# A change to a kernel

A Trainium2 kernel in Tile. Each change is traced through the code before it is run; then its result is given, and at the end why.

## The inputs

From the reference program:

~~~python
D_MODEL = 1024
BATCH = 1
SEQ = 256
DEPTH = 2
GRID_W = 64
CTX_LEN = 256
BRANCH_W = 512
N_BRANCH = 3
ML_HEADS = 4
ML_DH = 128
ML_W = ML_HEADS * ML_DH
ML_CHUNK = 64
ML_CONV = 3
DF_HEADS = 4
DF_DQK = 64
DF_DV = 128
DF_W = DF_HEADS * DF_DV
DF_QBLOCK = 128
ROPE_BASE = 10000.0
NA_HEADS = 8
NA_DH = 64
NA_W = NA_HEADS * NA_DH
NA_KH = 8
NA_KW = 16
NA_KBW = 2 * NA_KW
D_FF = 2816
EPS = 1e-6
IN_SIZES = (ML_W, ML_W, ML_W, ML_W, 4 * ML_HEADS,
            2 * DF_HEADS * DF_DQK, 2 * DF_HEADS * DF_DQK, DF_W,
            NA_W, NA_W, NA_W,
            N_BRANCH * D_MODEL)
D_IN = sum(IN_SIZES)
kernel_name = "hybrid_mlstm_diffattn_natten_macaron_dit"
_drawn_inputs = setup_inputs
def setup_inputs(seed: int = 0) -> dict:
    key = jax.random.key(seed)
    ks = jax.random.split(key, 24)
    D = D_MODEL
    def nrm(k, shape, s):
        return jax.random.normal(k, shape, jnp.float32) * s
    ib = nrm(ks[12], (DEPTH, 2, 1, ML_HEADS), 0.1)
    fb = 3.0 + 3.0 * jax.random.uniform(ks[13], (DEPTH, 2, 1, ML_HEADS), jnp.float32)
    return {
        'x': nrm(ks[0], (BATCH, SEQ, D), 1.0),
        'c': nrm(ks[1], (BATCH, D), 1.0),
        'ctx': nrm(ks[2], (BATCH, CTX_LEN, D), 1.0),
        'c_ctx': nrm(ks[3], (D,), 1.0),
        'w_ada': nrm(ks[4], (DEPTH, D, 9 * D), D ** -0.5),
        'b_ada': nrm(ks[5], (DEPTH, 9 * D), 0.02),
        'norm_g': 1.0 + nrm(ks[6], (DEPTH, 3, D), 0.05),
        'ffn_w1': nrm(ks[7], (DEPTH, 2, D, 2 * D_FF), D ** -0.5),
        'ffn_w2': nrm(ks[8], (DEPTH, 2, D_FF, D), D_FF ** -0.5),
        'w_in': nrm(ks[9], (DEPTH, D, D_IN), D ** -0.5),
        'ml_conv_w': nrm(ks[10], (DEPTH, ML_CONV, 2 * ML_W), ML_CONV ** -0.5),
        'ml_conv_b': nrm(ks[11], (DEPTH, 2 * ML_W), 0.02),
        'ml_gate_b': jnp.concatenate([ib, fb], axis=2).reshape(DEPTH, 4 * ML_HEADS),
        'ml_norm_g': 1.0 + nrm(ks[14], (DEPTH, ML_W), 0.05),
        'df_lambda': nrm(ks[15], (DEPTH, 4, DF_DQK), 0.1),
        'df_norm_g': 1.0 + nrm(ks[16], (DEPTH, DF_W), 0.05),
        'na_rel_bias': nrm(ks[17], (DEPTH, NA_HEADS, 2 * NA_KH - 1, 2 * NA_KW - 1), 0.1),
        'w_branch': nrm(ks[18], (DEPTH, N_BRANCH, BRANCH_W, D), BRANCH_W ** -0.5),
        'w_out': nrm(ks[19], (DEPTH, D, D), D ** -0.5),
        'final_g': 1.0 + nrm(ks[20], (D,), 0.05),
    }
def setup_inputs(seed=0):
    import zlib
    import numpy as np
    out = dict(_drawn_inputs(seed))
    spreads = {}
    factors = {'ml_conv_b': 8.0,
     'ml_norm_g': 4.601,
     'df_lambda': 8.0,
     'df_norm_g': 3.489,
     'na_rel_bias': 8.0}
    for name, (base, spread) in spreads.items():
        noise = np.random.default_rng([zlib.crc32(name.encode()), seed]).standard_normal(out[name].shape)
        drawn = base * np.exp(spread * noise) if base else spread * noise
        out[name] = __import__('jax').numpy.asarray(drawn.astype(out[name].dtype))
    for name, factor in factors.items():
        out[name] = (out[name] * factor).astype(out[name].dtype)
    return out
~~~

## The kernel

This version passes the check below.

~~~python
import math
from contextlib import ExitStack
import numpy as np
import concourse.bass as bass
import concourse.tile as tile
from concourse import mybir
from concourse._compat import with_exitstack
F32 = mybir.dt.float32
F32R = mybir.dt.float32r
AF = mybir.ActivationFunctionType
ALU = mybir.AluOpType
AX = mybir.AxisListType
P = 128
D = 1024
KC = D // P
L = 2
FF = 2816
NF = FF // P
NCTX = 256
NLAT = 256
T = NCTX + NLAT
NT = T // P
EPS = 1e-6
HML = 4
HDF = 4
HNA = 8
SLICES = (slice(0, NCTX), slice(NCTX, T))
W2CUT = (0, 8, 15, 22)
TILE_G = 52
MASKED = -1.0e30
class Beside:
    def __init__(self):
        self.now = []
    def add(self, gen, steps, ticks):
        self.now.append([gen, steps / max(ticks, 1), 0.0])
    def tick(self):
        for e in list(self.now):
            e[2] += e[1]
            while e[2] >= 1.0:
                e[2] -= 1.0
                if next(e[0], "end") == "end":
                    self.now.remove(e)
                    break
    def drain(self, gen=None):
        for e in list(self.now):
            if gen is None or e[0] is gen:
                for _ in e[0]:
                    pass
                self.now.remove(e)
@with_exitstack
def tile_backbone(ctx: ExitStack, tc: tile.TileContext, I, out: bass.AP):
    nc = tc.nc
    mm = nc.tensor.matmul
    ctx.enter_context(tc.manual_schedule(engines={mybir.EngineType.PE}))
    cp = ctx.enter_context(tc.tile_pool(name="cp", bufs=1))
    wp = ctx.enter_context(tc.tile_pool(name="wp", bufs=3))
    hp = ctx.enter_context(tc.tile_pool(name="hp", bufs=1))
    np_ = ctx.enter_context(tc.tile_pool(name="np", bufs=2))
    ps = ctx.enter_context(tc.tile_pool(name="ps", bufs=8, space=bass.MemoryType.PSUM))
    beside = Beside()
    tick = beside.tick
    def psum():
        return ps.tile([P, 512], F32, tag="p", name="p")
    def const(name, shape, eng=None):
        t = cp.tile(shape, F32, name="c_" + name)
        (eng or nc.scalar).dma_start(out=t, in_=I[name])
        return t
    cT = const("cT", [P, KC, 2])
    b_ada = const("b_ada", [P, L, 9, KC])
    norm_g = const("norm_g", [P, L, 3, KC])
    ident = const("ident", [P, P])
    x = cp.tile([P, KC, T], F32, name="x")
    for dt in range(KC):
        nc.scalar.dma_start(out=x[:, dt, :], in_=I["xT"][:, dt, :])
    final_g = const("final_g", [P, KC])
    ones = cp.tile([P, P], F32, name="ones")
    nc.gpsimd.memset(ones, 1.0)
    half = cp.tile([P, 8], F32, name="half")
    nc.gpsimd.memset(half, -0.5)
    modT = [cp.tile([P, 9, 2, KC], F32, name=f"modT{l}") for l in range(L)]
    amod = [cp.tile([P, 3, 2, KC], F32, name=f"amod{l}") for l in range(L)]
    gmod = [cp.tile([P, 3, 2, KC], F32, name=f"gmod{l}") for l in range(L)]
    sc = cp.tile([P, KC, 32], F32, name="sc")
    nc.gpsimd.memset(sc, 0.0)
    th = cp.tile([P, KC, 2], F32, name="cth")
    nc.scalar.activation(th, cT, AF.Tanh, scale=0.5)
    nc.vector.scalar_tensor_tensor(th, th, 1.0, cT, ALU.add, ALU.mult)
    nc.vector.tensor_scalar_mul(sc[:, :, 0:2], th, 0.5)
    def ada(l, mods):
        for mod in mods:
            pa = psum()
            for kc in range(KC):
                raw = wp.tile([P, 1024], F32, tag="raw", name="raw", bufs=4)
                nc.sync.dma_start(out=raw, in_=I["w_ada"][l, kc * P:(kc + 1) * P, mod * D:(mod + 1) * D])
                for j in range(4):
                    mm(pa[32 * j:32 * j + 32, 0:256], sc[:, kc, :], raw[:, j * 256:(j + 1) * 256],
                       start=kc == 0, stop=kc == KC - 1)
                yield
            rows = np_.tile([P, 256], F32, tag="rows", name="rows", bufs=1)
            nc.scalar.copy(rows, pa[:, 0:256])
            yield
            pt = psum()
            for q in range(2):
                nc.tensor.transpose(pt[:, q * P:(q + 1) * P], rows[:, q * P:(q + 1) * P], ident)
            v = pt[:, 0:256].rearrange("p (q j c) -> p j q c", q=2, j=4)
            for cls in range(2):
                nc.vector.tensor_tensor(
                    modT[l][:, mod, cls, :].rearrange("p (j q) -> p j q", j=4), v[:, :, :, cls],
                    b_ada[:, l, mod, :].rearrange("p (j q) -> p j q", j=4), ALU.add)
            which, what = divmod(mod, 3)
            if what == 1:
                for cls in range(2):
                    nc.vector.scalar_tensor_tensor(amod[l][:, which, cls, :], modT[l][:, mod, cls, :], 1.0,
                                                   norm_g[:, l, which, :], ALU.add, ALU.mult)
            elif what == 2:
                nc.vector.tensor_scalar_mul(gmod[l][:, which], modT[l][:, mod], 0.5 if which == 1 else 0.25)
    def split(hi, lo, src):
        nc.scalar.copy(hi, src)
        nc.vector.tensor_sub(lo, src, hi.bitcast(F32))
    def weights(src, n=1024, extra=None):
        raw = wp.tile([P, 1024], F32, tag="raw", name="raw", bufs=4)
        nc.sync.dma_start(out=raw[:, :n], in_=src)
        hi = (extra or wp).tile([P, 1024], F32R, tag="whi", name="whi")
        lo = (extra or wp).tile([P, 1024], F32R, tag="wlo", name="wlo")
        split(hi[:, :n], lo[:, :n], raw[:, :n])
        return hi, lo
    def three(dst, w, wat, a, aat, start, stop):
        mm(dst, w[0][:, wat], a[1][:, aat[0], aat[1]], start=start, stop=False)
        mm(dst, w[0][:, wat], a[0][:, aat[0], aat[1]], start=False, stop=False)
        mm(dst, w[1][:, wat], a[0][:, aat[0], aat[1]], start=False, stop=stop)
    def dense(pt, w, k0, a, at, first, last, n=KC):
        for k in range(n):
            three(pt[:, at], w, slice(k * P, (k + 1) * P), a, (k0 + k, at), first and k == 0, last and k == n - 1)
            tick()
    def split_pair(name):
        return (hp.tile([P, KC, T], F32R, tag="hhi", name="hhi"),
                hp.tile([P, KC, T], F32R, tag="hlo", name="hlo"))
    ssq = cp.tile([P, T], F32, name="ssq")
    def square_sum(dt, cs):
        if dt == 0:
            nc.scalar.activation(ssq[:, cs], x[:, dt, cs], AF.Square)
            return
        sq = np_.tile([P, 256], F32, tag="sq", name="sq", bufs=2)
        nc.scalar.activation(sq, x[:, dt, cs], AF.Square)
        nc.vector.tensor_tensor(ssq[:, cs], ssq[:, cs], sq, ALU.add)
    def rstd_rows(cs):
        n = (cs.stop - cs.start) // P
        p1 = psum()
        for t in range(n):
            mm(p1[:, t:t + 1], ssq[:, cs.start + t * P:cs.start + (t + 1) * P], ones[:, 0:1], start=True, stop=True)
        r = np_.tile([P, 4], F32, tag="r", name="r")
        nc.vector.tensor_scalar(r[:, :n], p1[:, :n], 1.0 / D, EPS, ALU.mult, ALU.add)
        nc.gpsimd.tensor_tensor(r[:, :n], r[:, :n], half[:, :n], ALU.pow)
        dg = np_.tile([P, 2, P], F32, tag="dg", name="dg", bufs=1)
        yield
        p2 = psum()
        for t in range(n):
            nc.vector.tensor_scalar_mul(dg[:, t, :], ident, r[:, t:t + 1])
            mm(p2[:, t * P:(t + 1) * P], ones, dg[:, t, :], start=True, stop=True)
        yield p2
    def norm_mod(l, which, h, cls):
        cs = SLICES[cls]
        rows = rstd_rows(cs)
        yield next(rows)
        rb = next(rows)
        for kc in range(KC):
            u = np_.tile([P, 256], F32, tag="u", name="u")
            shift = modT[l][:, 3 * which, cls, kc:kc + 1]
            nc.vector.scalar_tensor_tensor(u, x[:, kc, cs], amod[l][:, which, cls, kc:kc + 1], rb[:, 0:256],
                                           ALU.mult, ALU.mult)
            nc.scalar.activation(h[0][:, kc, cs], u, AF.Identity, bias=shift)
            nc.vector.scalar_tensor_tensor(h[1][:, kc, cs], u, shift, h[0][:, kc, cs].bitcast(F32),
                                           ALU.add, ALU.subtract)
        yield
    def residual(l, which, dt, pt, cls, nxt):
        cs = SLICES[cls]
        nc.vector.scalar_tensor_tensor(x[:, dt, cs], pt[:, cs], gmod[l][:, which, cls, dt:dt + 1],
                                       x[:, dt, cs], ALU.mult, ALU.add)
        if nxt:
            square_sum(dt, cs)
    def norm_begin(l, which, h, before):
        g = norm_mod(l, which, h, 0)
        if before:
            before(0)
        next(g)
        if before:
            before(1)
        next(g)
        if before:
            before(2)
        for _ in g:
            pass
        return norm_mod(l, which, h, 1)
    stack = {}
    def open_pool(name):
        e = stack["pool"] = ExitStack()
        return e.enter_context(tc.tile_pool(name=name, bufs=1, reuse_waits="tile"))
    def close_pool():
        stack.pop("pool").close()
    def ffn(l, i, classes, out_classes_next, before=None):
        which = 2 * i
        cs = slice(SLICES[classes[0]].start, SLICES[classes[-1]].stop)
        both = len(classes) == 2
        h = split_pair("h")
        w1 = I["w1"][l, i]
        w2 = I["w2"][l, i]
        gen = None
        if both:
            gen = norm_begin(l, which, h, before)
        else:
            for _ in norm_mod(l, which, h, classes[0]):
                pass
        pool = open_pool(f"ff{l}{i}")
        ghi = pool.tile([P, NF, T], F32R, name="ghi")
        glo = pool.tile([P, NF, T], F32R, name="glo")
        def act(j, pa, pb):
            g = pool.tile([P, T], F32, tag="g", name="g", bufs=1)[:, cs]
            nc.scalar.activation(g, pa[:, cs], AF.Tanh, scale=0.5)
            nc.vector.scalar_tensor_tensor(g, g, 1.0, pa[:, cs], ALU.add, ALU.mult)
            nc.vector.tensor_tensor(g, g, pb[:, cs], ALU.mult)
            split(ghi[:, j, cs], glo[:, j, cs], g)
        def w1_unit(k, extra=None):
            return weights(w1[k], extra=extra)
        if both:
            ws = [w1_unit(k, pool if k == 3 else None) for k in range(4)]
            pts = [psum() for _ in range(4)]
            for cls in (0, 1):
                at = SLICES[cls]
                for k in (0, 2):
                    for kc in range(KC):
                        for n in (k, k + 1):
                            three(pts[n][:, at], ws[n], slice(kc * P, (kc + 1) * P), h, (kc, at), kc == 0, kc == KC - 1)
                            tick()
                        if cls == 0 and k == 2 and kc == 3:
                            next(gen)
                    if cls == 0 and k == 0:
                        next(gen)
                    if cls == 1:
                        act(k // 2, pts[k], pts[k + 1])
        for j in range(2 if both else 0, NF):
            pts = []
            for k in (2 * j, 2 * j + 1):
                w = w1_unit(k)
                pts.append(psum())
                dense(pts[-1], w, 0, h, cs, True, True)
            act(j, *pts)
        g = (ghi, glo)
        cuts = list(zip(W2CUT, W2CUT[1:]))
        def unit(dt, u, extra=None):
            a, b = cuts[u]
            return weights(w2[dt][:, a * P:b * P], (b - a) * P, extra)
        def run(pt, w, u, at):
            a, b = cuts[u]
            dense(pt, w, a, g, at, a == 0, b == NF, b - a)
        def whole(dt):
            pt = psum()
            for u in range(len(cuts)):
                run(pt, unit(dt, u), u, cs)
            for cls in classes:
                residual(l, which, dt, pt, cls, cls in out_classes_next)
        if not both:
            for dt in range(KC):
                whole(dt)
            close_pool()
            return None
        for dt in range(KC - 2):
            whole(dt)
        p6, p6t, p7 = psum(), psum(), psum()
        for u in range(2):
            w = unit(6, u)
            run(p6, w, u, SLICES[0])
            run(p6t, w, u, SLICES[1])
        w6 = unit(6, 2, pool)
        c, t = SLICES
        run(p6, w6, 2, c)
        residual(l, which, 6, p6, 0, 0 in out_classes_next)
        w7 = [unit(7, u) for u in range(3)]
        for u in range(3):
            run(p7, w7[u], u, c)
        residual(l, which, 7, p7, 0, 0 in out_classes_next)
        def end(k):
            if k == 0:
                run(p6t, w6, 2, t)
                residual(l, which, 6, p6t, 1, 1 in out_classes_next)
            elif k == 1:
                run(p7, w7[0], 0, t)
                run(p7, w7[1], 1, t)
            else:
                run(p7, w7[2], 2, t)
                residual(l, which, 7, p7, 1, 1 in out_classes_next)
                close_pool()
        return end
    def mixers(l, before):
        full = l < L - 1
        c0 = 0 if full else NCTX
        qc = slice(c0, T)
        nq = T - c0
        qts = range(c0 // P, NT)
        lam_init = 0.8 - 0.6 * math.exp(-0.3 * l)
        allc = slice(0, T)
        wf = I["wf"][l]
        wv = I["wv"][l]
        h = split_pair("h")
        gen = norm_begin(l, 1, h, before)
        mp = open_pool(f"mx{l}")
        def small(shape, tag, bufs=2):
            return mp.tile(shape, F32, tag=tag, name=tag, bufs=bufs)
        def t2k(name):
            return mp.tile([P, T], F32, tag="t2k", name=name, bufs=17)
        def loaded(name, shape, src):
            t = mp.tile(shape, F32, name=name)
            nc.scalar.dma_start(out=t, in_=src)
            return t
        gb = loaded("gb", [P, 1], I["gate_b"][:, l:l + 1])
        cw = loaded("cw", [P, 2 * HML, 3], I["conv_w"][l])
        cb = loaded("cb", [P, 2 * HML], I["conv_b"][l])
        mg = loaded("mg", [P, 4], I["ml_g"][l])
        dfg = loaded("dfg", [P, 4], I["df_g"][l])
        def proj(tile_i, cs):
            w = weights(wf[tile_i])
            pt = psum()
            dense(pt, w, 0, h, cs, True, True)
            return pt
        def v_part(pts, w, u, ts):
            for k2 in range(2):
                kc = 2 * u + k2
                wat = slice(k2 * 512, (k2 + 1) * 512)
                for t in ts:
                    at = slice(t * P, (t + 1) * P)
                    mm(pts[t], h[0][:, kc, at], w[1][:, wat], start=kc == 0, stop=False)
                    mm(pts[t], h[0][:, kc, at], w[0][:, wat], start=False, stop=False)
                    mm(pts[t], h[1][:, kc, at], w[0][:, wat], start=False, stop=kc == KC - 1)
                    tick()
        def proj_v(vi):
            pts = [psum() for _ in range(NT)]
            for u in range(4):
                v_part(pts, weights(wv[vi, u]), u, range(NT))
            return pts
        def v_tile(name, ones_too=False):
            v = mp.tile([P, NT, HML, 132], F32, tag="v", name=name, bufs=2)
            if ones_too:
                nc.gpsimd.memset(v[:, :, :, 128:132], 1.0)
            return v
        def pow_rstd(ss, n):
            nc.vector.tensor_scalar(ss, ss, 1.0 / n, EPS, ALU.mult, ALU.add)
            nc.gpsimd.tensor_tensor(ss, ss, half[:, 0:4], ALU.pow)
        def transposed(tiles):
            pt = psum()
            for k, a in enumerate(tiles):
                nc.tensor.transpose(pt[:, k * P:(k + 1) * P], a, ident)
            return pt
        def spread(products, aux=None, steps=1, ticks=1):
            if aux:
                beside.add(aux, steps, ticks)
            for f in products:
                f()
            if aux:
                beside.drain(aux)
        ysum = mp.tile([P, KC, T], F32, name="ysum")
        def gate(i, dt, tag="tg"):
            pg = proj(28 + i * KC + dt, qc)
            t = t2k("tg2") if tag == "t2k" else mp.tile([P, T], F32, tag="tg", name="tg", bufs=2)
            nc.scalar.activation(t[:, qc], pg[:, qc], AF.Tanh, scale=0.5)
            return t
        def branch(i, d2, oT, tgs, y=None):
            w = weights(I["wb"][l, i, d2])
            for k2 in range(2):
                dt = 2 * d2 + k2
                tg = tgs[k2]
                pt = psum()
                for k in range(4):
                    three(pt[:, qc], w, slice((4 * k2 + k) * P, (4 * k2 + k + 1) * P), oT, (k, qc), k == 0, k == 3)
                    tick()
                if i == 0:
                    nc.vector.scalar_tensor_tensor(ysum[:, dt, qc], tg[:, qc], 1.0, pt[:, qc], ALU.add, ALU.mult)
                else:
                    nc.vector.scalar_tensor_tensor(tg[:, qc], tg[:, qc], 1.0, pt[:, qc], ALU.add, ALU.mult)
                    nc.vector.tensor_tensor(ysum[:, dt, qc], ysum[:, dt, qc], tg[:, qc], ALU.add)
                if y:
                    split(y[0][:, dt, qc], y[1][:, dt, qc], ysum[:, dt, qc])
        def merge(i, d2, oT):
            branch(i, d2, oT[0], [gate(i, 2 * d2 + k2) for k2 in range(2)])
        def out_pair():
            return (mp.tile([P, 4, T], F32R, tag="ohi", name="ohi", bufs=1),
                    mp.tile([P, 4, T], F32R, tag="olo", name="olo", bufs=1))
        v1 = v_tile("v1", True)
        pv1 = [psum() for _ in range(NT)]
        pg = psum()
        wv0, wv1 = weights(wv[0, 0]), weights(wv[0, 1])
        wg = weights(wf[TILE_G])
        v_part(pv1, wv0, 0, (0, 1))
        v_part(pv1, wv1, 1, (0, 1))
        next(gen)
        dense(pg, wg, 0, h, SLICES[0], True, True)
        next(gen)
        dense(pg, wg, 0, h, SLICES[1], True, True)
        z = t2k("z")
        nc.vector.tensor_scalar_add(z, pg, gb)
        v_part(pv1, wv0, 0, (2, 3))
        v_part(pv1, wv1, 1, (2, 3))
        for u in (2, 3):
            v_part(pv1, weights(wv[0, u]), u, range(NT))
        for t, pt in enumerate(pv1):
            nc.scalar.copy(v1[:, t, :, 0:128], pt.rearrange("p (h e) -> p h e", h=HML))
        e = t2k("e")
        nc.scalar.activation(e[0:64], z[0:64], AF.Abs)
        nc.scalar.activation(e[0:64], e[0:64], AF.Exp, scale=-1.0)
        nc.scalar.activation(e[0:64], e[0:64], AF.Ln, bias=1.0)
        lf = t2k("lf")
        nc.vector.scalar_tensor_tensor(lf[0:64], z[0:64], 0.0, e[0:64], ALU.min, ALU.subtract)
        def rev(a):
            return a.rearrange("p (s t) -> p s t", s=2)[:, :, ::-1]
        def fwd(a):
            return a.rearrange("p (s t) -> p s t", s=2)
        s0, si = t2k("s0"), t2k("si")
        nc.vector.tensor_copy(s0[0:32], lf[0:32])
        nc.vector.tensor_copy(fwd(s0[32:64]), rev(lf[32:64]))
        nc.vector.tensor_copy(si[0:32], z[64:96])
        nc.vector.tensor_copy(fwd(si[32:64]), rev(z[96:128]))
        def scan(a, op):
            b = t2k("scan")
            d = 1
            while d < T:
                nc.vector.tensor_copy(b[0:64, 0:d], a[0:64, 0:d])
                nc.vector.tensor_tensor(b[0:64, d:T], a[0:64, d:T], a[0:64, 0:T - d], op)
                a, b = b, (a if d > 1 else t2k("scan2"))
                d *= 2
            return a
        bc = scan(s0, ALU.add)
        gs = t2k("gs")
        nc.vector.tensor_sub(gs[0:64], si[0:64], bc[0:64])
        cm = scan(gs, ALU.max)
        ms = t2k("ms")
        nc.vector.tensor_scalar_max(ms[0:64], cm[0:64], 0.0)
        zt = t2k("zt")
        mt = mp.tile([64, T], F32, name="mt")
        nc.vector.tensor_copy(zt[0:32], gs[0:32])
        nc.vector.tensor_copy(fwd(zt[32:64]), rev(gs[32:64]))
        nc.vector.tensor_copy(mt[0:32], ms[0:32])
        nc.vector.tensor_copy(fwd(mt[32:64]), rev(ms[32:64]))
        nc.vector.tensor_tensor(zt[64:96], bc[0:32], ms[0:32], ALU.add)
        nc.vector.tensor_tensor(fwd(zt[96:128]), rev(bc[32:64]), rev(ms[32:64]), ALU.add)
        ztT = mp.tile([P, NT, 4, HML], F32, name="ztT")
        em = mp.tile([P, NT, 2, HML], F32, name="em")
        def gates_done():
            pz = transposed([zt[:, t * P:(t + 1) * P] for t in range(NT)])
            nc.vector.tensor_copy(ztT, pz.rearrange("p (t g c) -> p t g c", t=NT, g=4)[:, :, :, 0:HML])
            nc.scalar.activation(em, ztT[:, :, 2:4, :], AF.Exp, scale=-1.0)
        nc.vector.tensor_scalar_mul(mg, mg, 0.5)
        nc.vector.tensor_scalar_mul(dfg, dfg, 1.0 - lam_init)
        def conv_silu(pt, ti, cs):
            nseg = (cs.stop - cs.start) // 256
            src = pt[:, cs].rearrange("p (s t) -> p s t", s=nseg)
            y = t2k("y")
            yv = y[:, cs].rearrange("p (s t) -> p s t", s=nseg)
            nc.vector.tensor_scalar(yv, src, cw[:, ti, 1:2], cb[:, ti:ti + 1], ALU.mult, ALU.add)
            nc.vector.scalar_tensor_tensor(yv[:, :, 1:256], src[:, :, 0:255], cw[:, ti, 0:1], yv[:, :, 1:256],
                                           ALU.mult, ALU.add)
            nc.vector.scalar_tensor_tensor(yv[:, :, 0:255], src[:, :, 1:256], cw[:, ti, 2:3], yv[:, :, 0:255],
                                           ALU.mult, ALU.add)
            t = t2k("yt")
            nc.scalar.activation(t[:, cs], y[:, cs], AF.Tanh, scale=0.5)
            nc.vector.scalar_tensor_tensor(y[:, cs], t[:, cs], 1.0, y[:, cs], ALU.add, ALU.mult)
            return y
        qk = {}
        def ml_qk(hd):
            qk[hd] = (conv_silu(proj(hd, qc), hd, qc), conv_silu(proj(4 + hd, allc), 4 + hd, allc))
        reach = {}
        for a in range(NT):
            reach[0, a] = [b for b in range(NT) if b >= a and b in qts]
            reach[1, a] = [b for b in range(NT) if b in qts and
                           ((a < 2 and (b >= 2 or b <= a)) or (a >= 2 and 2 <= b <= a))]
        hs = {b: mp.tile([P, HML, P], F32, tag="hs", name="hs", bufs=4) for b in qts}
        hss = {b: mp.tile([P, 4], F32, tag="hss", name="hss", bufs=4) for b in qts}
        qscale = 0.25 * 128 ** -0.5
        def in_runs(bs):
            runs = []
            for b in bs:
                if runs and runs[-1][1] == b:
                    runs[-1][1] = b + 1
                else:
                    runs.append([b, b + 1])
            return [slice(b0 * P, b1 * P) for b0, b1 in runs]
        def ml_head(hd):
            q, k = qk.pop(hd)
            pm = []
            for dr in range(2):
                pn = psum()
                r = 32 * dr + hd
                mm(pn[:, qc], nident[0:64, r:r + 1].to_broadcast([64, P]), mt[:, qc], start=True, stop=True)
                nm = t2k("nm")
                nc.scalar.copy(nm[:, qc], pn[:, qc])
                pm.append(nm)
                yield
            pw = {}
            for a in range(NT):
                at = slice(a * P, (a + 1) * P)
                rs = slice(c0, T) if a < 2 else slice(NCTX, T)
                pS = psum()
                mm(pS[:, rs], k[:, at], q[:, rs], start=True, stop=True)
                for dr in range(2):
                    bs = reach[dr, a]
                    if not bs:
                        continue
                    w = t2k("w")
                    gcol = ztT[:, a, dr, hd:hd + 1]
                    if a in bs:
                        nc.vector.scalar_tensor_tensor(w[:, at], pm[dr][:, at], gcol, tri[:, dr, :], ALU.add, ALU.add)
                        nc.scalar.activation(w[:, at], w[:, at], AF.Exp)
                    for bb in in_runs([b for b in bs if b != a]):
                        nc.scalar.activation(w[:, bb], pm[dr][:, bb], AF.Exp, bias=gcol)
                    for bb in in_runs(bs):
                        nc.vector.scalar_tensor_tensor(w[:, bb], pS[:, bb], qscale, w[:, bb], ALU.mult, ALU.mult)
                    pw[dr, a] = w
                yield
            yield
            for b in qts:
                bb = slice(b * P, (b + 1) * P)
                pv = psum()
                for dr in range(2):
                    ks = [a for a in range(NT) if b in reach[dr, a]]
                    for a in ks:
                        mm(pv[:, 256 * dr:256 * dr + 130], pw[dr, a][:, bb], v1[:, a, hd, 0:130],
                           start=a == ks[0], stop=a == ks[-1])
                den = small([P, 2], "den", 4)
                nc.vector.tensor_copy(den, pv.rearrange("p (d c) -> p d c", d=2)[:, :, 128])
                nc.vector.scalar_tensor_tensor(den, den, -1.0, den, ALU.mult, ALU.max)
                nc.vector.tensor_tensor(den, den, em[:, b, :, hd], ALU.max)
                nc.vector.reciprocal(den, den)
                nc.vector.tensor_scalar_mul(hs[b][:, hd, :], pv[:, 0:128], den[:, 0:1])
                nc.vector.scalar_tensor_tensor(hs[b][:, hd, :], pv[:, 256:384], den[:, 1:2], hs[b][:, hd, :],
                                               ALU.mult, ALU.add)
                junk = small([P, P], "junk", 1)
                nc.scalar.activation(junk, hs[b][:, hd, :], AF.Square, accum_out=hss[b][:, hd:hd + 1])
                yield
        def normed(hs, hss):
            for b in qts:
                pow_rstd(hss[b], P)
                nc.vector.tensor_tensor(hs[b], hs[b], hss[b].unsqueeze(2).to_broadcast([P, HML, P]), ALU.mult)
        def ml_out(hd, oT):
            po = proj(8 + hd, qc)
            to = t2k("to")
            nc.scalar.activation(to[:, qc], po[:, qc], AF.Tanh, scale=0.5)
            pt = transposed([hs[b][:, hd, :] for b in qts])
            v = t2k("ov")[:, qc]
            nc.vector.tensor_scalar_mul(v, pt[:, 0:nq], mg[:, hd:hd + 1])
            nc.vector.scalar_tensor_tensor(v, to[:, qc], 1.0, v, ALU.add, ALU.mult)
            split(oT[0][:, hd, qc], oT[1][:, hd, qc], v)
        def rope(pt, cs, tag):
            y = t2k(tag)
            nc.scalar.copy(y[:, cs], pt[:, cs])
            lat = SLICES[1]
            pr = psum()
            mm(pr[:, 0:256], perm, y[:, lat], start=True, stop=True)
            t = mp.tile([P, 256], F32, tag="rt", name="rt", bufs=1)
            nc.vector.tensor_tensor(t, pr[:, 0:256], sinT, ALU.mult)
            nc.vector.tensor_tensor(y[:, lat], y[:, lat], cosT, ALU.mult)
            nc.vector.tensor_tensor(y[:, lat], y[:, lat], t, ALU.add)
            return y
        def df_qk(hd):
            pq = proj(12 + hd, qc)
            pk = proj(16 + hd, allc)
            qk[hd] = (rope(pq, qc, "dq"), rope(pk, allc, "dk"))
        ds, dss = {}, {}
        def piped(stages, items):
            state = {}
            for step in range(len(items) + len(stages) - 1):
                for s, f in enumerate(stages):
                    n = step - s
                    if 0 <= n < len(items):
                        state[n] = f(items[n], state.get(n))
                        yield
        def df_head(hd):
            q, k = qk.pop(hd)
            def scores(b, _):
                bb = slice(b * P, (b + 1) * P)
                nk = T if b >= 2 else NCTX
                es = []
                mx = small([P, 2], "dmx", 4)
                sm = small([P, 2], "dsm", 4)
                pSs = [psum(), psum()]
                for j in range(2):
                    jj = slice(64 * j, 64 * j + 64)
                    mm(pSs[j][:, 0:nk], q[jj, bb], k[jj, 0:nk], start=True, stop=True)
                for j, pS in enumerate(pSs):
                    nc.vector.reduce_max(out=mx[:, j:j + 1], in_=pS[:, 0:nk], axis=AX.X)
                    nc.vector.tensor_scalar_mul(mx[:, j:j + 1], mx[:, j:j + 1], -0.125)
                    e = t2k("de")
                    nc.scalar.activation(e[:, 0:nk], pS[:, 0:nk], AF.Exp, bias=mx[:, j:j + 1], scale=0.125,
                                         accum_out=sm[:, j:j + 1])
                    es.append(e)
                nc.vector.reciprocal(sm, sm)
                nc.vector.tensor_tensor(sm[:, 1:2], sm[:, 1:2], nlam[:, l:l + 1], ALU.mult)
                nc.vector.tensor_scalar_mul(es[0][:, 0:nk], es[0][:, 0:nk], sm[:, 0:1])
                nc.vector.scalar_tensor_tensor(es[0][:, 0:nk], es[1][:, 0:nk], sm[:, 1:2], es[0][:, 0:nk],
                                               ALU.mult, ALU.add)
                return es[0]
            def turned(b, p):
                nk = T if b >= 2 else NCTX
                pt = transposed([p[:, a * P:(a + 1) * P] for a in range(nk // P)])
                pT = t2k("pT")
                nc.scalar.copy(pT[:, 0:nk], pt[:, 0:nk])
                return pT
            def read(b, pT):
                nk = T if b >= 2 else NCTX
                po = psum()
                for a in range(nk // P):
                    mm(po[:, 0:P], pT[:, a * P:(a + 1) * P], vdv[:, a, hd * P:(hd + 1) * P],
                       start=a == 0, stop=a == nk // P - 1)
                junk = small([P, P], "junk", 1)
                nc.scalar.activation(junk, po[:, 0:P], AF.Square, accum_out=dss[b][:, hd:hd + 1])
                nc.vector.tensor_copy(ds[b][:, hd, :], po[:, 0:P])
            return piped((scores, turned, read), list(qts))
        def df_out(oT):
            for hd in range(HDF):
                pt = transposed([ds[b][:, hd, :] for b in qts])
                nc.scalar.mul(oT[0][:, hd, qc], pt[:, 0:nq], dfg[:, hd:hd + 1])
                nc.vector.scalar_tensor_tensor(oT[1][:, hd, qc], pt[:, 0:nq], dfg[:, hd:hd + 1],
                                               oT[0][:, hd, qc].bitcast(F32), ALU.mult, ALU.subtract)
        relb = I["relb"]
        def na_bias(b, hp2):
            raw = t2k("braw").rearrange("p (r c) -> p r c", c=64)
            for r2 in range(2):
                r = 2 * (b - 2) + r2
                for j in range(2):
                    src = bass.AP(relb.tensor, relb.offset + ((l * HNA + 2 * hp2 + j) * 15 + 7 - r) * 127,
                                  [[1, 64], [127, 4], [1, 64]])
                    nc.gpsimd.dma_start(out=raw[64 * r2:64 * r2 + 64, 4 * j:4 * j + 4, :], in_=src)
            bt = t2k("bias")
            nc.vector.scalar_tensor_tensor(bt.rearrange("p (r c) -> p r c", c=64),
                                           raw[:, :, ::-1], 8.0,
                                           nmask.unsqueeze(1).to_broadcast([P, 8, 64]), ALU.mult, ALU.add)
            return bt
        def na_qk(hp2):
            got = []
            for ti, cs, name in ((20 + hp2, qc, "nq"), (24 + hp2, allc, "nk")):
                pt = proj(ti, cs)
                t = t2k(name)
                nc.scalar.copy(t[:, cs], pt[:, cs])
                got.append(t)
            qk[hp2] = got
        ns, nsum = {}, {}
        def na_pair(hp2):
            q, k = qk.pop(hp2)
            bias = {b: na_bias(b, hp2) for b in (2, 3)}
            def scores(b, _):
                bb = slice(b * P, (b + 1) * P)
                nk = T if b >= 2 else NCTX
                pSs = [psum(), psum()]
                for j in range(2):
                    jj = slice(64 * j, 64 * j + 64)
                    mm(pSs[j][:, 0:nk], q[jj, bb], k[jj, 0:nk], start=True, stop=True)
                es = []
                for j, pS in enumerate(pSs):
                    hd = 2 * hp2 + j
                    if b >= 2:
                        nc.vector.tensor_tensor(pS[:, NCTX:T], pS[:, NCTX:T], bias[b][:, 256 * j:256 * (j + 1)], ALU.add)
                    mx = small([P, 1], "nmx", 4)
                    nc.vector.reduce_max(out=mx, in_=pS[:, 0:nk], axis=AX.X)
                    nc.vector.tensor_scalar_mul(mx, mx, -0.125)
                    e = t2k("ne")
                    nc.scalar.activation(e[:, 0:nk], pS[:, 0:nk], AF.Exp, bias=mx, scale=0.125,
                                         accum_out=nsum[b][:, hd:hd + 1])
                    es.append(e)
                nc.vector.reciprocal(nsum[b][:, 2 * hp2:2 * hp2 + 2], nsum[b][:, 2 * hp2:2 * hp2 + 2])
                return es
            def turned(b, es):
                nk = T if b >= 2 else NCTX
                got = []
                for e in es:
                    pt = transposed([e[:, a * P:(a + 1) * P] for a in range(nk // P)])
                    pT = t2k("nT")
                    nc.scalar.copy(pT[:, 0:nk], pt[:, 0:nk])
                    got.append(pT)
                return got
            def read(b, pTs):
                nk = T if b >= 2 else NCTX
                po = psum()
                for j, pT in enumerate(pTs):
                    hd = 2 * hp2 + j
                    for a in range(nk // P):
                        mm(po[:, 64 * j:64 * j + 64], pT[:, a * P:(a + 1) * P], vnv[:, a, hd * 64:(hd + 1) * 64],
                           start=a == 0, stop=a == nk // P - 1)
                two = slice(2 * hp2, 2 * hp2 + 2)
                nc.vector.tensor_tensor(ns[b][:, two, :], po[:, 0:128].rearrange("p (h d) -> p h d", h=2),
                                        nsum[b][:, two].unsqueeze(2).to_broadcast([P, 2, 64]), ALU.mult)
            return piped((scores, turned, read), list(qts))
        def na_out(oT):
            for k in range(4):
                pt = transposed([ns[b][:, 2 * k:2 * k + 2, :].rearrange("p h d -> p (h d)") for b in qts])
                nc.scalar.copy(oT[0][:, k, qc], pt[:, 0:nq])
                nc.vector.tensor_sub(oT[1][:, k, qc], pt[:, 0:nq], oT[0][:, k, qc].bitcast(F32))
        def do(f, *a):
            return lambda: f(*a)
        nb = len(qts)
        ml_qk(0)
        gates_done()
        for hd in range(3):
            spread([do(ml_qk, hd + 1)], ml_head(hd), 7 + nb, 16)
        vd = v_tile("vd")
        vdv = vd.rearrange("p t h c -> p t (h c)")
        def df_v():
            for t, pt in enumerate(proj_v(1)):
                nc.scalar.copy(vdv[:, t, 0:512], pt)
        spread([df_v], ml_head(3), 7 + nb, 32)
        normed(hs, hss)
        df_qk(0)
        oT = [out_pair()]
        for hd in range(HML):
            ml_out(hd, oT[0])
        for b in qts:
            ds[b] = mp.tile([P, HML, P], F32, tag="hs", name="ds", bufs=4)
            dss[b] = mp.tile([P, 4], F32, tag="hss", name="dss", bufs=4)
        for hd in range(3):
            spread([do(df_qk, hd + 1), do(merge, 0, hd, oT)], df_head(hd), 3 * nb, 38)
        vn = v_tile("vn")
        vnv = vn.rearrange("p t h c -> p t (h c)")
        def na_v():
            for t, pt in enumerate(proj_v(2)):
                nc.scalar.copy(vnv[:, t, 0:512], pt)
        spread([do(merge, 0, 3, oT), na_v], df_head(3), 3 * nb, 50)
        normed(ds, dss)
        na_qk(0)
        oT = [out_pair()]
        df_out(oT[0])
        for b in qts:
            ns[b] = mp.tile([P, HNA, 64], F32, tag="hs", name="ns", bufs=4)
            nsum[b] = small([P, HNA], "nsum", 4)
        for hp2 in range(3):
            spread([do(na_qk, hp2 + 1), do(merge, 1, hp2, oT)], na_pair(hp2), 3 * nb, 38)
        tgs = []
        spread([do(merge, 1, 3, oT)] + [lambda dt=dt: tgs.append(gate(2, dt, "t2k")) for dt in range(6)],
               na_pair(3), 3 * nb, 60)
        for dt in (6, 7):
            tgs.append(gate(2, dt, "t2k"))
        oT = [out_pair()]
        na_out(oT[0])
        y = split_pair("y")
        for d2 in range(4):
            branch(2, d2, oT[0], tgs[2 * d2:2 * d2 + 2], y)
        beside.drain()
        def out_tile(dt, pt, w, at):
            dense(pt, w, 0, y, at, True, True)
        for dt in range(KC - 3 if full else KC):
            pt = psum()
            out_tile(dt, pt, weights(I["wo"][l, dt]), qc)
            for cls in (0, 1) if full else (1,):
                residual(l, 1, dt, pt, cls, True)
        if not full:
            close_pool()
            return None
        rest = []
        for dt in range(KC - 3, KC):
            rest.append((dt, psum(), weights(I["wo"][l, dt])))
            out_tile(*rest[-1], SLICES[0])
            residual(l, 1, dt, rest[-1][1], 0, True)
        def end(k):
            dt, pt, w = rest[k]
            out_tile(dt, pt, w, SLICES[1])
            residual(l, 1, dt, pt, 1, True)
            if k == 2:
                close_pool()
        return end
    for _ in ada(0, (1, 0)):
        pass
    for dt in range(KC):
        for cls in (0, 1):
            square_sum(dt, SLICES[cls])
    nident = const("nident", [P, P])
    tri = const("tri", [P, 2, P])
    perm = const("perm", [P, P])
    cosT = const("cosT", [P, 256])
    sinT = const("sinT", [P, 256])
    nmask = const("nmask", [P, 64])
    nlam = cp.tile([P, L], F32, name="nlam")
    with tc.tile_pool(name="lamp", bufs=1) as lp:
        lv = lp.tile([P, L, 4, 64], F32, name="lv")
        nc.scalar.dma_start(out=lv, in_=I["df_lam"].unsqueeze(0).to_broadcast([P, L, 4, 64]))
        pr = lp.tile([P, L, 2, 64], F32, name="pr")
        nc.vector.tensor_tensor(pr, lv[:, :, 0::2, :], lv[:, :, 1::2, :], ALU.mult)
        ls = lp.tile([P, L, 2], F32, name="ls")
        nc.vector.tensor_reduce(out=ls, in_=pr, axis=AX.X, op=ALU.add)
        nc.scalar.activation(ls, ls, AF.Exp)
        for l in range(L):
            li = 0.8 - 0.6 * math.exp(-0.3 * l)
            nc.vector.tensor_sub(nlam[:, l:l + 1], ls[:, l, 1:2], ls[:, l, 0:1])
            nc.vector.tensor_scalar_add(nlam[:, l:l + 1], nlam[:, l:l + 1], -li)
    def vectors(*of):
        for l, mods in of:
            yield from ada(l, mods)
    end = None
    for l in range(L):
        last = l == L - 1
        beside.add(ada(l, (2, 3, 4)), 30, 480)
        end = ffn(l, 0, (0, 1), (0, 1), end)
        beside.drain()
        beside.add(ada(l, (5, 6, 7)), 30, 600)
        end = mixers(l, end)
        beside.add(vectors((l, (8,))) if last else vectors((l, (8,)), (l + 1, (0, 1))), 10 if last else 30, 300 if last else 480)
        end = ffn(l, 1, (1,) if last else (0, 1), (0, 1), end)
        beside.drain()
    rows = rstd_rows(SLICES[1])
    next(rows)
    rb = next(rows)
    for kc in range(KC):
        o = np_.tile([P, 256], F32, tag="u", name="o")
        nc.vector.scalar_tensor_tensor(o, x[:, kc, SLICES[1]], final_g[:, kc:kc + 1], rb[:, 0:256], ALU.mult, ALU.mult)
        nc.sync.dma_start(out=out[kc * P:(kc + 1) * P, :], in_=o)
def _rope():
    t = np.arange(NLAT)
    row = (t // 64).astype(np.float32)
    col = (t % 64).astype(np.float32)
    fr = (np.float32(10000.0) ** (-np.arange(0, 32, 2, dtype=np.float32) / np.float32(32))).astype(np.float32)
    ang = np.concatenate([row[:, None] * fr, col[:, None] * fr], axis=-1).astype(np.float32)
    return np.cos(ang).T.astype(np.float32), np.sin(ang).T.astype(np.float32)
def _constants():
    eye = np.eye(P, dtype=np.float32)
    s = np.arange(P)
    tri = np.zeros((P, 2, P), np.float32)
    tri[:, 0, :] = np.where(s[:, None] <= s[None, :], 0.0, MASKED)
    tri[:, 1, :] = np.where(s[:, None] >= s[None, :], 0.0, MASKED)
    cos, sin = _rope()
    cosT = np.tile(cos, (4, 1))
    sinT = np.concatenate([-sin, sin, -sin, sin], axis=0)
    perm = np.zeros((P, P), np.float32)
    for m in range(P):
        perm[m + 32 if (m // 32) % 2 == 0 else m - 32, m] = 1.0
    c = np.arange(64)
    lo = np.clip(c - 8, 0, 48)
    ok = (c[None, :] >= lo[:, None]) & (c[None, :] < lo[:, None] + 16)
    nmask = np.tile(np.where(ok, 0.0, MASKED).astype(np.float32), (2, 1))
    return dict(ident=eye, nident=-eye, tri=tri, perm=perm, cosT=cosT, sinT=np.ascontiguousarray(sinT), nmask=nmask)
def _layout(i):
    a = {k: np.asarray(v) for k, v in i.items()}
    o = {}
    def cols(v, *lead):
        return np.ascontiguousarray(np.moveaxis(v.reshape(*v.shape[:-1], -1, P), -1, 0))
    o["xT"] = np.ascontiguousarray(
        np.concatenate([a["ctx"][0], a["x"][0]], 0).T.reshape(KC, P, T).transpose(1, 0, 2))
    o["cT"] = np.ascontiguousarray(np.stack([a["c_ctx"], a["c"][0]], -1).reshape(KC, P, 2).transpose(1, 0, 2))
    o["w_ada"] = np.ascontiguousarray(a["w_ada"])
    o["b_ada"] = cols(a["b_ada"]).reshape(P, L, 9, KC)
    o["norm_g"] = cols(a["norm_g"])
    o["final_g"] = cols(a["final_g"])
    def blocks(w, n):
        lead = w.shape[:-2]
        k = w.shape[-2] // P
        w = w.reshape(*lead, k, P, n, P)
        m = len(lead)
        return np.ascontiguousarray(np.moveaxis(w, (m + 2, m + 1, m, m + 3), (m, m + 1, m + 2, m + 3))).reshape(
            *lead, n, P, k * P)
    w1 = a["ffn_w1"].reshape(L, 2, D, 2, NF, P).transpose(0, 1, 2, 4, 3, 5).reshape(L, 2, D, 2 * FF)
    o["w1"] = blocks(w1, 2 * NF)
    o["w2"] = blocks(a["ffn_w2"], KC)
    w_in = a["w_in"]
    gate = w_in[:, :, 2048:2064].reshape(L, D, 2, 2, HML)
    gpad = np.zeros((L, D, 4, 32), w_in.dtype)
    gpad[:, :, 0, :HML] = gate[:, :, 0, 1]
    gpad[:, :, 1, :HML] = gate[:, :, 1, 1]
    gpad[:, :, 2, :HML] = gate[:, :, 0, 0]
    gpad[:, :, 3, :HML] = gate[:, :, 1, 0]
    gpad = gpad.reshape(L, D, P)
    at = 2064
    mq, mk, mv, mo = (w_in[:, :, 512 * j:512 * (j + 1)] for j in range(4))
    dq, dk, dv, nq, nk, nv = (w_in[:, :, at + 512 * j:at + 512 * (j + 1)] for j in range(6))
    gates = w_in[:, :, at + 3072:]
    o["wf"] = blocks(np.concatenate([mq, mk, mo, dq, dk, nq, nk, gates, gpad], -1), TILE_G + 1)
    wv = np.stack([mv, dv, nv], 1)
    o["wv"] = np.ascontiguousarray(wv.reshape(L, 3, 4, 2, P, 512).transpose(0, 1, 2, 4, 3, 5)).reshape(L, 3, 4, P, 1024)
    wb = blocks(a["w_branch"], KC)
    o["wb"] = np.ascontiguousarray(wb.reshape(L, 3, 4, 2, P, 512).transpose(0, 1, 2, 4, 3, 5)).reshape(L, 3, 4, P, 1024)
    o["wo"] = blocks(a["w_out"], KC)
    o["conv_w"] = np.ascontiguousarray(a["ml_conv_w"].reshape(L, 3, 8, P).transpose(0, 3, 2, 1))
    o["conv_b"] = np.ascontiguousarray(a["ml_conv_b"].reshape(L, 8, P).transpose(0, 2, 1))
    gb = a["ml_gate_b"].reshape(L, 2, 2, HML)
    gbp = np.zeros((L, 4, 32), gb.dtype)
    gbp[:, 0, :HML] = gb[:, 0, 1]
    gbp[:, 1, :HML] = gb[:, 1, 1]
    gbp[:, 2, :HML] = gb[:, 0, 0]
    gbp[:, 3, :HML] = gb[:, 1, 0]
    o["gate_b"] = np.ascontiguousarray(gbp.reshape(L, P).T)
    o["ml_g"] = np.ascontiguousarray(a["ml_norm_g"].reshape(L, 4, P).transpose(0, 2, 1))
    o["df_g"] = np.ascontiguousarray(a["df_norm_g"].reshape(L, 4, P).transpose(0, 2, 1))
    o["df_lam"] = np.ascontiguousarray(a["df_lambda"])
    rel = np.zeros((L, HNA, 15, 127), a["na_rel_bias"].dtype)
    rel[:, :, :, 48:79] = a["na_rel_bias"][:, :, :, ::-1]
    o["relb"] = rel
    o.update(_constants())
    return o
def kernel(**inputs):
    import concourse.bacc as _bacc
    from concourse.bass_utils import run_bass_kernel_spmd as _run
    nc = _bacc.Bacc("TRN2", target_bir_lowering=False, num_devices=1)
    arrays, aps = {}, {}
    for name, a in _layout(inputs).items():
        arrays[f"in_{name}"] = a
        aps[name] = nc.dram_tensor(f"in_{name}", a.shape, mybir.dt.from_np(a.dtype), kind="ExternalInput").ap()
    out = nc.dram_tensor("out_0", (D, NLAT), F32, kind="ExternalOutput").ap()
    with tile.TileContext(nc) as tc:
        tile_backbone(tc, aps, out)
    r = _run(nc, [arrays], core_ids=[0])
    return np.ascontiguousarray(r.results[0]["out_0"].T).reshape(1, NLAT, D)
~~~

## The check

Each version is built for the chip and then run in the instruction-level simulator with its race detector on. The run must end, and the outputs must be finite and agree with the reference within bounds. A version can fail by a data race, a semaphore race, a deadlock, NaN or inf, wrong values, a read of memory that it has not written, or a refusal by the build. The simulator fills memory that was never written with NaN and refuses most reads of bytes that still belong to an earlier tile. Tile gives a tile its slot at its first write; tiles of one tag take their slots in the order in which the code first writes them, while other ready work may be reordered; a deadlock over slots is found when the kernel is built.

## Change 1, to the kernel above

~~~diff
--- before.py
+++ after.py
@@ -163,6 +163,7 @@
         rows = rstd_rows(cs)
         yield next(rows)
         rb = next(rows)
+        yield
         for kc in range(KC):
             u = np_.tile([P, 256], F32, tag="u", name="u")
             shift = modT[l][:, 3 * which, cls, kc:kc + 1]
@@ -179,18 +180,23 @@
         if nxt:
             square_sum(dt, cs)
     def norm_begin(l, which, h, before):
-        g = norm_mod(l, which, h, 0)
-        if before:
-            before(0)
+        g, g1 = norm_mod(l, which, h, 0), norm_mod(l, which, h, 1)
+        if before is None:
+            vec = ada(l, (3 * which,))
+            for f in (g, g1, vec, vec, vec, vec, g, g1):
+                next(f)
+            for _ in vec:
+                pass
+            next(g)
+            next(g1)
+            return g1
+        before(0)
         next(g)
-        if before:
-            before(1)
+        before(1)
         next(g)
-        if before:
-            before(2)
-        for _ in g:
-            pass
-        return norm_mod(l, which, h, 1)
+        next(g)
+        before(2)
+        return g1
     stack = {}
     def open_pool(name):
         e = stack["pool"] = ExitStack()
@@ -231,10 +237,10 @@
                         for n in (k, k + 1):
                             three(pts[n][:, at], ws[n], slice(kc * P, (kc + 1) * P), h, (kc, at), kc == 0, kc == KC - 1)
                             tick()
-                        if cls == 0 and k == 2 and kc == 3:
-                            next(gen)
+                        if cls == 0 and k == 0 and kc in (3, KC - 1):
+                            next(gen, None)
                     if cls == 0 and k == 0:
-                        next(gen)
+                        next(gen, None)
                     if cls == 1:
                         act(k // 2, pts[k], pts[k + 1])
         for j in range(2 if both else 0, NF):
@@ -389,15 +395,16 @@
         wv0, wv1 = weights(wv[0, 0]), weights(wv[0, 1])
         wg = weights(wf[TILE_G])
         v_part(pv1, wv0, 0, (0, 1))
+        next(gen)
         v_part(pv1, wv1, 1, (0, 1))
         next(gen)
+        next(gen)
         dense(pg, wg, 0, h, SLICES[0], True, True)
-        next(gen)
+        v_part(pv1, wv0, 0, (2, 3))
+        v_part(pv1, wv1, 1, (2, 3))
         dense(pg, wg, 0, h, SLICES[1], True, True)
         z = t2k("z")
         nc.vector.tensor_scalar_add(z, pg, gb)
-        v_part(pv1, wv0, 0, (2, 3))
-        v_part(pv1, wv1, 1, (2, 3))
         for u in (2, 3):
             v_part(pv1, weights(wv[0, u]), u, range(NT))
         for t, pt in enumerate(pv1):
@@ -492,6 +499,8 @@
                 nc.scalar.copy(nm[:, qc], pn[:, qc])
                 pm.append(nm)
                 yield
+            yield
+            yield
             pw = {}
             for a in range(NT):
                 at = slice(a * P, (a + 1) * P)
@@ -546,9 +555,10 @@
             nc.vector.tensor_scalar_mul(v, pt[:, 0:nq], mg[:, hd:hd + 1])
             nc.vector.scalar_tensor_tensor(v, to[:, qc], 1.0, v, ALU.add, ALU.mult)
             split(oT[0][:, hd, qc], oT[1][:, hd, qc], v)
-        def rope(pt, cs, tag):
-            y = t2k(tag)
+        def rope(y, pt, cs):
             nc.scalar.copy(y[:, cs], pt[:, cs])
+            yield
+            yield
             lat = SLICES[1]
             pr = psum()
             mm(pr[:, 0:256], perm, y[:, lat], start=True, stop=True)
@@ -556,11 +566,17 @@
             nc.vector.tensor_tensor(t, pr[:, 0:256], sinT, ALU.mult)
             nc.vector.tensor_tensor(y[:, lat], y[:, lat], cosT, ALU.mult)
             nc.vector.tensor_tensor(y[:, lat], y[:, lat], t, ALU.add)
-            return y
         def df_qk(hd):
-            pq = proj(12 + hd, qc)
-            pk = proj(16 + hd, allc)
-            qk[hd] = (rope(pq, qc, "dq"), rope(pk, allc, "dk"))
+            qk[hd] = []
+            for ti, cs, name in ((12 + hd, qc, "dq"), (16 + hd, allc, "dk")):
+                pt = proj(ti, cs)
+                y = t2k(name)
+                qk[hd].append(y)
+                g = rope(y, pt, cs)
+                next(g)
+                beside.add(g, 2, 6)
+                turning.append(g)
+        turning = []
         ds, dss = {}, {}
         def piped(stages, items):
             state = {}
@@ -694,17 +710,14 @@
             return lambda: f(*a)
         nb = len(qts)
         ml_qk(0)
-        gates_done()
-        for hd in range(3):
-            spread([do(ml_qk, hd + 1)], ml_head(hd), 7 + nb, 16)
         vd = v_tile("vd")
         vdv = vd.rearrange("p t h c -> p t (h c)")
-        def df_v():
-            for t, pt in enumerate(proj_v(1)):
-                nc.scalar.copy(vdv[:, t, 0:512], pt)
-        spread([df_v], ml_head(3), 7 + nb, 32)
+        for t, pt in enumerate(proj_v(1)):
+            nc.scalar.copy(vdv[:, t, 0:512], pt)
+        gates_done()
+        for hd in range(4):
+            spread([do(ml_qk, hd + 1) if hd < 3 else do(df_qk, 0)], ml_head(hd), 9 + nb, 16)
         normed(hs, hss)
-        df_qk(0)
         oT = [out_pair()]
         for hd in range(HML):
             ml_out(hd, oT[0])
@@ -712,12 +725,16 @@
             ds[b] = mp.tile([P, HML, P], F32, tag="hs", name="ds", bufs=4)
             dss[b] = mp.tile([P, 4], F32, tag="hss", name="dss", bufs=4)
         for hd in range(3):
+            while turning:
+                beside.drain(turning.pop())
             spread([do(df_qk, hd + 1), do(merge, 0, hd, oT)], df_head(hd), 3 * nb, 38)
         vn = v_tile("vn")
         vnv = vn.rearrange("p t h c -> p t (h c)")
         def na_v():
             for t, pt in enumerate(proj_v(2)):
                 nc.scalar.copy(vnv[:, t, 0:512], pt)
+        while turning:
+            beside.drain(turning.pop())
         spread([do(merge, 0, 3, oT), na_v], df_head(3), 3 * nb, 50)
         normed(ds, dss)
         na_qk(0)
@@ -731,10 +748,10 @@
         tgs = []
         spread([do(merge, 1, 3, oT)] + [lambda dt=dt: tgs.append(gate(2, dt, "t2k")) for dt in range(6)],
                na_pair(3), 3 * nb, 60)
-        for dt in (6, 7):
-            tgs.append(gate(2, dt, "t2k"))
+        tgs.append(gate(2, 6, "t2k"))
         oT = [out_pair()]
         na_out(oT[0])
+        tgs.append(gate(2, 7, "t2k"))
         y = split_pair("y")
         for d2 in range(4):
             branch(2, d2, oT[0], tgs[2 * d2:2 * d2 + 2], y)
@@ -761,7 +778,7 @@
             if k == 2:
                 close_pool()
         return end
-    for _ in ada(0, (1, 0)):
+    for _ in ada(0, (1,)):
         pass
     for dt in range(KC):
         for cls in (0, 1):
~~~

### Trace

1. The hunks, in order.
   - `norm_mod` gains a `yield` after `rb = next(rows)` (tags `r`, `dg`, `u`, `p`).
   - `norm_begin` runs both classes when `before is None`, with `ada(l, (3 * which,))` between. Otherwise it calls `next(g)` twice before `before(2)`, so the `hhi`/`hlo` writes move.
   - `ffn` moves its `next(gen)` calls into k = 0.
   - `mixers` moves its `next(gen)` calls and the order of `pg` and `pv1`.
   - `ml_head` gets two more yields.
   - `rope` becomes a generator; `df_qk` queues it in `beside` and in `turning`.
   - `vd` is produced before `gates_done`. Head 3 runs beside `df_qk(0)`. `turning` is drained before each `df_head`.
   - `gate(2, 7)` moves after `na_out`.
   - The startup `ada` keeps only mod 1.

2. Stages of `norm_mod`. Next 1 computes `p1` and `r`. Next 2 writes `dg`, makes `p2`, and stops at the new `yield`. Next 3 runs the kc loop that writes `h`, and stops at the last `yield`. A fourth call ends it. Each caller therefore needs three calls.

3. `before is None`. This holds only for `ffn(0, 0)`: the mixers always get an `end` from a two-class `ffn`, and `ffn(1, 1)` has one class and never calls `norm_begin`. Calls: g 1, g1 1, vec 4, g 2, g1 2, vec to its end, g 3, g1 3.
   - Does `shift` read `modT[0][:, 0]` before it is written? `vec` has 8 + 1 yields. Its loop finishes with the two `tensor_tensor` writes to `modT[l][:, mod, cls, :]`, before g 3. `amod` comes from mod 1, still done at startup. Closed.
   - Slots: two `r` tiles in `np_` with bufs=2. The one `dg` slot is first written by g; both of g's matmuls precede g1's first write, so PE order cannot block. PSUM holds p1, p1, pa, p2, p2, pt: six of 8.
   - The returned g1 stands at its last yield; `next(gen, None)` tolerates its end.

4. `ffn` with `before`. g1 is fresh. At cls 0, k = 0 it is advanced at kc = 3, at kc = 7 and after the kc loop: three calls, so all eight kc of `h[:, :, 256:512]` are written before cls 1 reads them. `before(2)` is already complete, so `ssq[:, 256:512]` and x tiles 5 to 7 are final for class 1. The non-two-class path exhausts the generator.

5. `next(g)` number 3 before `before(2)`. With `before` from the mixers, `out_tile` still reads `y = split_pair("y")`, which has tags `hhi`/`hlo` in `hp`, bufs=1, the same slots that `h[0][:, kc, cs] = ...` now wants first. Can it deadlock or overwrite?
   - The first write of h needs y's release, and a release depends on all accessors, the `before(2)` matmuls included. So h's write waits for them and nothing is overwritten.
   - A cycle would need a `before(2)` instruction to depend on h. PE order is before(0), p1, before(1), p2, before(2); stage 3 has no PE instruction. The matmuls need `rest` weights split earlier, `rest` PSUM tiles already written, and y.
   - Ticks can run `ada` on `raw`, `rows` and `p`, none held by the blocked stage except one `p` slot for p2; it also holds two `u` slots. PSUM: rest up to 3, p2, pa, pt make 6 of 8.
   - The residual uses `sq`, not `u`. ACT and DVE work is reordered by readiness, so the blocked activations do not hold back the `rows` copy or the residual.
   - With `before` from `ffn`, `end` reads `ghi`/`glo`, not h, and the old h has no later reader.
   The suspicion closes on the slot rule.

6. `mixers` opening. Three `next(gen)` calls precede `dense(pg, wg, 0, h, SLICES[1])` and the (2, 3) parts, so class 1 is written first. `whi` holds wv0, wv1 and wg: exactly 3 of 3, and the next `weights` call follows their last readers. `pg` takes two complete groups in disjoint columns; the Trainium skill's PSUM page says `first_mm` clears bits and not data, so columns 0:256 stay. PSUM: pv1 four, pg, pa, p2 make 7, with p1 freed before p2.

7. `ml_head` yields: 2 + 2 + 4 + 1 + nb = 9 + nb, matching `9 + nb`. `spread` drains it anyway, so the number affects pace only.

8. `rope`. Next 1 copies `pt` to y at once. Each further step costs 3 ticks (rate 2/6); on the third next, the rotation runs and the generator ends, and `tick` removes it.
   - Can `df_head` read an unrotated q or k? `df_head(hd)` pops `qk[hd]` when called. Before hd = 0..2, and again before hd = 3, `while turning: beside.drain(turning.pop())` finishes both generators; one already finished is not in `now`, and the loop finds nothing. Closed.
   - `qk` keys: `df_qk(0)` sets `qk[0]`, popped by `ml_head(0)` long before; `ml_head(3)` pops `qk[3]`, which `df_qk(0)` does not touch. Each list has two tiles in order q, k. `turning` is bound before any call.
   - `rt` bufs=1: each rope writes and reads it within one step. `pr` is one transient bank.
   - t2k with head 3: q, k 2, pm 2, w 8, dq, dk 2 make 14 of 17. Heads 0 to 2 keep the earlier pattern: 2 + 2 + 8 + 2 plus one or two `yt`, at most 16.

9. `vd` earlier. Tag `v` has bufs=2: v1 and vd live together. `vn` is first written after head 3 was drained, so v1 is released. The read uses columns 0:512 of 528, all written by four copies. `gates_done` still precedes every `ml_head`, so `ztT` and `em` exist; zt keeps its t2k slot longer, with only q and k of head 0 beside it.

10. `gate(2, 7)` reads h before `y` is first written in `branch`, so the `hhi` slot order holds. `tgs` keeps index order 0..7, and `tgs[6:8]` is complete before `branch(2, 3)`. `out_pair` follows `merge(1, 3)`, the last reader of the former pair.

11. Forecast. No step found a missing writer, a cycle or a bank shared by open groups. The riskiest new access is the h write ahead of y's last reads in step 5; it closes because the `before(2)` matmuls depend on nothing in that write, while y's slot is released only after them. A pass is expected.

Verdict before the run: it passes the check (chance of passing: 85 in 100).

### Result

The version passed the check.

## Why change 1 passed

A near version read memory that it had not written, or went out of bounds:

~~~text
RuntimeError: Attempt to read data for sbuf tensor modT0_95 (id: 14) accessed memory that's uninitialized
~~~

From that version to this one:

~~~diff
--- before.py
+++ after.py
@@ -164,4 +164,5 @@
         yield next(rows)
         rb = next(rows)
+        yield
         for kc in range(KC):
             u = np_.tile([P, 256], F32, tag="u", name="u")
@@ -180,16 +181,21 @@
             square_sum(dt, cs)
     def norm_begin(l, which, h, before):
-        g = norm_mod(l, which, h, 0)
-        if before:
-            before(0)
+        g, g1 = norm_mod(l, which, h, 0), norm_mod(l, which, h, 1)
+        if before is None:
+            vec = ada(l, (3 * which,))
+            for f in (g, g1, vec, vec, vec, vec, g, g1):
+                next(f)
+            for _ in vec:
+                pass
+            next(g)
+            next(g1)
+            return g1
+        before(0)
         next(g)
-        if before:
-            before(1)
+        before(1)
         next(g)
-        if before:
-            before(2)
-        for _ in g:
-            pass
-        return norm_mod(l, which, h, 1)
+        next(g)
+        before(2)
+        return g1
     stack = {}
     def open_pool(name):
@@ -233,5 +239,7 @@
                             tick()
                         if cls == 0 and k == 0 and kc in (3, KC - 1):
-                            next(gen)
+                            next(gen, None)
+                    if cls == 0 and k == 0:
+                        next(gen, None)
                     if cls == 1:
                         act(k // 2, pts[k], pts[k + 1])
@@ -390,4 +398,5 @@
         next(gen)
         v_part(pv1, wv1, 1, (0, 1))
+        next(gen)
         next(gen)
         dense(pg, wg, 0, h, SLICES[0], True, True)
~~~

The easiest place to break is `shift = modT[l][:, 3 * which, cls, kc:kc + 1]` in the first `ffn`. Startup now runs only `ada(0, (1,))`, and the later calls for layer 0 cover mods 2 to 8, so nothing but `vec = ada(l, (3 * which,))` writes `modT[0][:, 0]`.

Two things keep it right: `for _ in vec: pass` finishes the two `tensor_tensor` writes, and the new `yield` after `rb = next(rows)` stops the second `next` of `g` and `g1` before the kc loop. Only the third `next`, after `vec`, reads `shift`. Without that `yield`, the second `next` would trace the reads ahead of the writes (not run).

The near version kept the short startup but had no `vec` in `norm_begin`. Its message says that `modT0` was read uninitialized; likely the reader is the `shift` operand of the `activation` or of the `scalar_tensor_tensor` that follows it, since the message names only the tensor. The deciding rule is the checker's: an operand such as `shift` may not be read from memory never written.

The class 0 h writes ahead of `before(2)`, which the kernel before the change already traced there, also hold: h takes the `hhi`/`hlo` slots at its first write, so it waits for y's last readers, and those matmuls need nothing from it.

On a chip. No chip run of this version is shown, and a pass in the simulator leaves that open.

The trace in hindsight. Step 3 decided it: it asked whether `shift` precedes its writer, counted 8 + 1 yields in `vec`, and placed the writes before the third calls. Step 2's count of three calls supports it.

Step 9 is false in "with only q and k of head 0 beside it": `ml_qk(0)` also takes two `yt` tiles, and the gate chain's earlier tiles can still be held. Recounted, the chain takes 12 `t2k` tiles (`zt` among them) and `ml_qk(0)` 4, so 16 of 17 even with none released; the conclusion stands.

Steps 1, 5 and 11 are false where they take the h write ahead of `before(2)` as new or moved. In the kernel before the change, the second `next(g)` already ran the kc loop ahead of `before(2)`; now the third does, and step 1's "twice" counts only the calls after `before(1)`. That order already passed in the kernel above, so step 5's doubt about a slot cycle between h and y was settled there, and this result agrees. The result settles step 8's doubt about unrotated q or k in the simulator.

To carry over. When a startup computation is moved into a generator that runs among others, find the one remaining writer of each value and check, yield by yield, that it has written the value before the first step that reads the value.
